# A change to a kernel

A Trainium2 kernel in raw Bass. Each change is traced through the code before it is run; then its result is given, and at the end why.

## The inputs

From the reference program:

~~~python
D_MODEL = 1024
BATCH = 1
SEQ = 256
DEPTH = 2
N_MIXERS = 2
N_RWKV_LAYERS = (DEPTH + 1) // 2
N_DSA_LAYERS = DEPTH // 2
N_META = 16
D_FF = 2816
NORM_EPS = 1e-6
HEAD_DIM = 64
ROPE_DIM = HEAD_DIM // 4
ROPE_THETA = 500000.0
RWKV_HEADS = D_MODEL // HEAD_DIM
D_DECAY_LORA = 64
D_AAA_LORA = 64
D_GATE_LORA = 160
RWKV_LN_EPS = 64e-5
ATT_HEADS = D_MODEL // HEAD_DIM
ATT_KV_HEADS = 4
ATT_GROUP = ATT_HEADS // ATT_KV_HEADS
IDX_HEADS = 8
IDX_DIM = 64
TOPK_MAX = 256
Q_BLOCK = 128
ATT_Q_W = ATT_HEADS * HEAD_DIM
ATT_KV_W = ATT_KV_HEADS * HEAD_DIM
IDX_Q_W = IDX_HEADS * IDX_DIM
ATT_SPLITS = (ATT_Q_W, ATT_Q_W + ATT_KV_W, ATT_Q_W + 2 * ATT_KV_W,
              ATT_Q_W + 2 * ATT_KV_W + IDX_Q_W, ATT_Q_W + 2 * ATT_KV_W + IDX_Q_W + IDX_DIM)
ATT_IN_W = ATT_Q_W + 2 * ATT_KV_W + IDX_Q_W + IDX_DIM + IDX_HEADS
DEPTH_2 = 1
HEAD_DIM_A = 64
N_HEADS_A = 8
WIDTH_A = N_HEADS_A * HEAD_DIM_A
DILATED_BRANCHES = ((128, 1), (512, 4), (2048, 16))
N_HEADS_B = 8
def setup_inputs(seed=0):
    out = dict(first_inputs(seed))
    for name, value in second_inputs(seed + 1).items():
        if name != "x":
            out[name + "_2"] = value
    return out
def setup_inputs(seed=0):
    import zlib
    import numpy as np
    out = dict(_drawn_inputs(seed))
    spreads = {}
    factors = {'rk_w1': 3.436,
     'rk_w2': 3.603,
     'rk_k_k': 3.227,
     'rk_lnx_g': 2.735,
     'at_q_g': 8.0,
     'at_k_g': 8.0,
     'norm_mix_g_2': 3.861,
     'qnorm_a_g_2': 8.0,
     'knorm_a_g_2': 7.873,
     'cq_norm_g_2': 8.0,
     'ckv_norm_g_2': 7.044,
     'qnorm_b_g_2': 8.0,
     'knorm_b_g_2': 8.0,
     'norm_ffn_g_2': 4.856}
    for name, (base, spread) in spreads.items():
        noise = np.random.default_rng([zlib.crc32(name.encode()), seed]).standard_normal(out[name].shape)
        drawn = base * np.exp(spread * noise) if base else spread * noise
        out[name] = __import__('jax').numpy.asarray(drawn.astype(out[name].dtype))
    for name, factor in factors.items():
        out[name] = (out[name] * factor).astype(out[name].dtype)
    return out
~~~

## The kernel

This version passes the check below. Parts that the changes do not touch are left out, as marked.

~~~python
import math
from contextlib import ExitStack, contextmanager
import numpy as np
import concourse.bass as bass
from concourse import mybir
F32 = mybir.dt.float32
F32R = mybir.dt.float32r
I32 = mybir.dt.int32
ALU = mybir.AluOpType
ACT = mybir.ActivationFunctionType
AX = mybir.AxisListType
D = 1024
KC = D // 128
# ... lines 14 to 24 left out
BLK = 96
CH = 32
NCH = 9
NB = 3
TP = NB * BLK
# ... lines 30 to 46 left out
U0, G0, UN, GN, UW = {}, {}, {}, {}, {}
_u = _g = 0
for _name, _n, _m, _w in STAGES:
    U0[_name], G0[_name], UN[_name], GN[_name], UW[_name] = _u, _g, _n, _m, _w
# ... lines 51 to 53 left out
RAW = 4
# ... lines 55 to 70 left out
def shape_constants():
# ... lines 72 to 74 left out
    half = np.arange(128) // 64
# ... lines 76 to 135 left out
class Link:
    def __init__(self, eng, sem):
        self.eng, self.sem, self.n, self.i, self.per = eng, sem, 0, None, 0
    def value(self):
        return self.n if self.i is None else self.i * self.per + self.n
    def do(self, ins):
        ins.then_inc(self.sem, 1)
        self.n += 1
    def sync(self):
        self.eng.wait_ge(self.sem, self.value())
    def __call__(self, ins):
        self.do(ins)
        self.sync()
    @contextmanager
    def loop(self, times, per):
        first = self.n
        with self.eng.Fori(0, times) as i:
            self.i, self.per = i, per
            yield i
            assert self.n - first == per, f"steps {self.n - first}, not {per}"
        self.i = None
        self.n = first + per * times
# ... lines 158 to 184 left out
def build(nc, t):
    ctx = ExitStack()
    with ctx:
        used = [0]
        class Region:
            def __init__(self, start):
                self.here = start
            def __call__(self, name, shape, dtype=F32):
                size = 4 * int(np.prod(shape[1:]))
                x = nc.alloc_sbuf_tensor_at(name, shape, dtype, offset=self.here)
                self.here += (size + 31) // 32 * 32
                used[0] = max(used[0], self.here)
                return x
# ... lines 198 to 203 stand in the diff
        h = keep("h", [128, KC, T])
        ident = keep("ident", [128, 128])
        ones = keep("ones", [128, 128])
        bo64 = keep("bo64", [128, 128])
        vec = keep("vec", [128, NVEC])
        ss = keep("ss", [128, T])
        rstd = keep("rstd", [128, T])
# ... lines 211 to 234 left out
        outt = ff("outt", [128, KC, SEQ])
        rk = Region(after_x1)
        hn = rk("hn", [128, KC, T])
        xx = rk("xx", [128, KC, T])
# ... lines 239 to 244 stand in the diff
        gh = rk("gh", [80, 2, T])
        gh_h = rk("gh_h", [80, 2, T], F32R)
        gh_l = rk("gh_l", [80, 2, T], F32R)
        wend = rk("wend", [128, KC, NCH])
        first = rk("first", [128, KC, NCH])
        R_ = rk("R_", [128, KC, TP])
        K_ = rk("K_", [128, KC, TP])
        V_ = rk("V_", [128, KC, TP])
        A_ = rk("A_", [128, KC, TP])
        B_ = rk("B_", [128, KC, TP])
        w_at = rk.here
        W_ = rk("W_", [128, KC, TP])
        masks = rk("masks", [128, 10, BLK])
# ... lines 258 to 260 left out
        r2 = Region(after_x1)
        wst = r2("wst", [128, KC, TP])
        Wc = r2("Wc", [128, KC, TP])
        ktmp = Region(after_x0)("ktmp", [128, KC, TP])
        kden = Region(arena)("kden", [128, KC, T])
        sc = Region(arena)
        U_ = sc("U_", [96, NB, 512])
# ... lines 268 to 289 stand in the diff
        vt = ds_("vt", [96, NB, 256])
        rot_a = ds_("rot_a", [128, 128])
        cs_a = ds_("cs_a", [128, 2, T])
        cap = ds_("cap", [128, 2, T])
# ... lines 294 to 297 left out
        m8 = ds_("m8", [128, 8])
# ... lines 299 to 338 left out
        PS = ctx.enter_context(nc.psum_tensor("PS", [128, 8, 512], F32))
        s_raw = [sem(f"raw_arrived{i}") for i in range(RAW)]
        s_hi = sem("hi_split")
        s_lo = sem("lo_split")
# ... lines 343 to 357 left out
        s_dve, s_act, s_pool = sem("dve_step"), sem("act_step"), sem("pool_step")
        s_h0 = sem("h_arrived")
        s_const = sem("constants_arrived")
        s_rkc = sem("scan_masks_arrived")
# ... lines 362 to 366 left out
        s_part = sem("part_of_unit")
        s_wa, s_dec = sem("decay_and_a_drained"), sem("decay_ready")
        s_kk, s_kksq, s_kkm, s_kkr = sem("kk_made"), sem("kk_squared"), sem("kk_summed"), sem("kk_root")
        s_rkr, s_bonm, s_bon = sem("bonus_products"), sem("bonus_summed"), sem("bonus_made")
# ... lines 371 to 377 stand in the diff
        s_sam, s_sau, s_dsm, s_s = sem("sa_product"), sem("sa_made"), sem("state_product"), sem("state_made")
        s_ysm, s_yse, s_ym, s_yc = sem("ys_product"), sem("ys_added"), sem("intra_product"), sem("y_added")
        s_mum, s_yc2, s_ysq, s_vm = sem("y_mean"), sem("y_centred"), sem("y_squared"), sem("y_var_sum")
        s_bv, s_bvr = sem("y_var"), sem("y_root")
# ... lines 382 to 397 left out
        after = {"f0": None, "f1": "f2", "f2": None, "f3": None}
        gain = {"f0": norm_col(0, 0), "f1": norm_col(0, 2), "f2": norm_col(1, 0), "f3": norm_col(1, 2)}
        def hv(n, a, b=None):
            b = a + 1 if b is None else b
# ... lines 402 to 407 stand in the diff
            link = Link(sp, None)
            r_arrived, r_split = sp.alloc_register("arrived"), sp.alloc_register("split")
            sp.dma_start(h[:, :, :], t["h0"]).then_inc(s_h0, 16)
            for dst, name in ((ident, "ident"), (ones, "ones"), (bo64, "bo64"), (vec, "vec")):
                sp.dma_start(dst[:, :], t[name]).then_inc(s_const, 16)
            def load(name):
                src, w, u0 = t["w_" + name], UW[name], U0[name]
                def body(us, i):
                    for u in us:
                        U = u0 + u
                        arrived, split = val(16 * (U // RAW), i, 16), val(2 * (U - RAW + 1), i, 8)
                        s = src[u] if i is None else src[bass.ds(i * 4 + u, 1)].rearrange("o p w -> (o p) w")
                        if i is not None:
# ... lines 421 to 426 stand in the diff
                        sp.dma_start(raw[U % RAW][:, 0:w], s).then_inc(s_raw[U % RAW], 16)
                turns(link, UN[name], 4, 0, body, RAW - u0 if u0 < RAW else 0)
            for name, *_ in STAGES:
                load(name)
            sp.wait_ge(s_free, G0["b_ff2"] + 8)
            sp.dma_start(t["out"], outt[:, :, :]).then_inc(s_out, 16)
            sp.wait_ge(s_out, 16)
# ... lines 434 to 439 stand in the diff
                    for u in us:
                        U = u0 + u
                        for q, part in enumerate(halves(w)):
                            pool.wait_ge(s_hi, val(2 * U + q + 1, i, 8))
                            if U >= SPL:
                                pool.wait_ge(s_unit, val(2 * (U - SPL) + q + 1, i, 8))
                            nc.gpsimd.tensor_tensor(wlo[U % SPL][:, part], raw[U % RAW][:, part],
# ... lines 447 to 452 stand in the diff
            for hd in range(16):
                e, g = hd % 2, hd // 4
                for b in range(2):
                    nk = META + 128 * (b + 1)
                    rows = slice(64 * e, 64 * e + 64)
                    vb = [(vt[0:min(BLK, nk - BLK * j), j, g * 64:g * 64 + 64], BLK * j, min(BLK, nk - BLK * j))
                          for j in range(-(-nk // BLK))]
# ... lines 460 to 509 left out
        def _(pe):
            link = Link(pe, None)
            mm = nc.tensor.matmul
# ... lines 513 to 520 left out
            def norm_sum(name, n):
                pe.wait_ge(s_ssa, 8 * (N0[name] + 1))
                mm(PS[:, 6, 0:n], ones[:, :], ss[:, 0:n], start=True, stop=True).then_inc(s_nmm, 1)
            def project(name, n, b, x, norm=None, straight=0):
                def body(us, i):
                    for u in us:
                        U, G = U0[name] + u, G0[name] + u
                        for mi in range(2):
                            pe.wait_ge(s_lo, val(2 * U + mi + 1, i, 8))
# ... lines 530 to 546 left out
            def project_down(name, n, hh, hl, stride, nk, ready):
                half = nk // 2
# ... lines 549 to 596 left out
            def attention(which):
                jobs, j0 = JOBS[which]
                for j in range(len(jobs) + 3):
                    if j < len(jobs):
# ... lines 601 to 603 left out
                        mm(PS[:, j % 2, 0:x["nk"]], x["q"], x["k"], start=True, stop=True).then_inc(s_lgm, 1)
# ... lines 605 to 630 left out
            pe.wait_ge(s_lo, 2 * U + 2)
# ... lines 632 to 639 left out
            pe.wait_ge(s_lo, 2 * U + 2)
# ... lines 641 to 649 left out
            pe.wait_ge(s_lo, 2 * U + 2)
# ... lines 651 to 660 left out
            for c in range(KC):
                if c >= 2:
                    pe.wait_ge(s_kkr, c - 1)
                mm(PS[:, 4 + c % 2, 0:T], bo64[:, :], ktmp[:, c, 0:T], start=True, stop=True).then_inc(s_kkm, 1)
            for c in range(KC):
                pe.wait_ge(s_rkr, c + 1)
# ... lines 667 to 741 stand in the diff
                    if ch:
                        pe.wait_ge(s_s, 8 * half + ch)
                        for p, e in heads:
                            last = mm(PS[r, 3 + e, p * 64:p * 64 + 64],
                                      A_[64 * e:64 * e + 64, 4 * half + p, ch * CH:ch * CH + CH],
                                      S_[ch % 2][64 * e:64 * e + 64, p * 64:p * 64 + 64], start=True, stop=True)
                        last.then_inc(s_sam, 1)
                    if ch < NCH - 1:
                        if ch:
                            pe.wait_ge(s_sau, 8 * half + ch)
# ... lines 752 to 756 left out
                    if ch:
                        if ch > 2:
                            pe.wait_ge(s_yse, 8 * half + ch - 2)
# ... lines 760 to 765 left out
                pe.wait_ge(s_sau, 8 * half + 8)
                for p in range(4):
                    if p >= 2:
                        pe.wait_ge(s_yc, 4 * half + p - 1)
# ... lines 770 to 775 left out
            for c in range(KC):
                if c == 0:
                    pe.wait_ge(s_yc, KC)
                if c >= 2:
                    pe.wait_ge(s_yc2, c - 1)
                mm(PS[:, 4 + c % 2, 0:T], bo64[:, :], K_[:, c, 0:T], start=True, stop=True).then_inc(s_mum, 1)
            for c in range(KC):
# ... lines 783 to 785 left out
                mm(PS[:, 6 + c % 2, 0:T], bo64[:, :], A_[:, c, 0:T], start=True, stop=True).then_inc(s_vm, 1)
            U = U0["g2"]
            pe.wait_ge(s_lo, 2 * U + 2)
# ... lines 789 to 807 left out
            pe.wait_ge(s_lo, 2 * U + 2)
# ... lines 809 to 916 left out
        def _(dve):
# ... lines 918 to 1055 left out
                        step(v.tensor_tensor_reduce(lg[:, c % 2, 0:nk], PS[:, j % 2, 0:nk], x["add"], x["scale"],
                                                    NEG * 100, ALU.add, ALU.max, amx[:, c:c + 1]))
# ... lines 1058 to 1073 left out
            def drain2(name, u, dst, rows=slice(0, 128), n=T):
                U, G = U0[name] + u, G0[name] + u
                dve.wait_ge(s_unit, 2 * (U + 1))
                v.tensor_copy(dst, PS[rows, bank(G):bank(G) + 2, 0:n]).then_inc(s_free, 1)
# ... lines 1078 to 1093 left out
            dve.wait_ge(s_ssa, 8 * N0["rk"] + 8)
# ... lines 1095 to 1101 left out
            def mix(s, which):
# ... lines 1103 to 1107 left out
                if s >= 2:
                    dve.wait_ge(s_unit, 2 * U0[("rk_k", "rk_v", "lora_wa", "lora_g")[s - 2]])
# ... lines 1110 to 1118 left out
            for u in range(4):
                drain2("rk_k", u, K_[:, 2 * u:2 * u + 2, 0:T])
            mix(3, 1)
            for u in range(4):
                drain2("rk_v", u, V_[:, 2 * u:2 * u + 2, 0:T])
# ... lines 1124 to 1137 left out
            for m in range(KC):
# ... lines 1139 to 1141 left out
                else:
                    dve.wait_ge(s_unit, 2 * (U0["wa2"] + 1))
                v.tensor_scalar(W_[:, m, 0:T], PS[:, bank(G), 0:T], col(VEC["w0"] + m), None, ALU.add).then_inc(s_wa, 1)
                v.tensor_scalar(a_g[:, m, :], PS[:, bank(G) + 1, 0:T], col(VEC["a0"] + m), None, ALU.add).then_inc(s_free, 1)
            for c in range(KC):
                v.tensor_scalar(A_[:, c, 0:T], K_[:, c, 0:T], col(VEC["k_k"] + c), None, ALU.mult).then_inc(s_kk, 1)
# ... lines 1148 to 1167 left out
            step(v.scalar_tensor_tensor(A_[:, :, 1:TP], A_[:, :, 1:TP], -1.0, Wc[:, :, 0:TP - 1], ALU.mult, ALU.mult))
            step(v.tensor_copy(A_[:, :, 0:TP:CH], first[:, :, :]))
            step(v.tensor_tensor(R_[:, :, :], R_[:, :, :], Wc[:, :, :], ALU.mult))
            step(v.reciprocal(Wc[:, :, :], Wc[:, :, :]))
            step(v.tensor_tensor(B_[:, :, :], B_[:, :, :], Wc[:, :, :], ALU.mult))
            step(v.tensor_tensor(K_[:, :, :], K_[:, :, :], Wc[:, :, :], ALU.mult))
            for c in range(KC):
# ... lines 1175 to 1230 stand in the diff
                dve.wait_ge(s_yv, 4 * half + 4)
                for ch in range(NCH):
                    b, r = ch // 3, slice(CH * (ch % 3), CH * (ch % 3) + CH)
                    if ch:
                        dve.wait_ge(s_sam, 8 * half + ch)
                        us = U_[r, b, :].rearrange("s (p e i) -> s e p i", e=2, i=64)
                        v.tensor_tensor(us, us, PS[r, 3:5, 0:256].rearrange("s e (p i) -> s e p i", i=64),
                                        ALU.add).then_inc(s_sau, 1)
                    if ch < NCH - 1:
# ... lines 1240 to 1247 left out
                        dve.wait_ge(s_dsm, 8 * half + ch + 1)
                        v.tensor_tensor(new[:, :], add, PS[:, 5, 0:256], ALU.add).then_inc(s_s, 1)
                        dve.wait_ge(s_s, 8 * half + ch + 1)
                    if ch:
                        dve.wait_ge(s_ysm, 8 * half + ch)
# ... lines 1253 to 1255 left out
                dve.wait_ge(s_yse, 8 * half + 8)
                for p in range(4):
                    dve.wait_ge(s_ym, 4 * half + p + 1)
                    c = 4 * half + p
                    v.tensor_tensor(K_[:, c, :], K_[:, c, :], PS[:, p % 2, 0:TP], ALU.add).then_inc(s_yc, 1)
            dve.wait_ge(s_yc, KC)
# ... lines 1262 to 1265 left out
            for c in range(KC):
                dve.wait_ge(s_vm, c + 1)
                v.tensor_scalar(B_[:, c, 0:T], PS[:, 6 + c % 2, 0:T], 1 / HD, LN_EPS, ALU.mult, ALU.add).then_inc(s_bv, 1)
# ... lines 1269 to 1278 left out
            for g in range(4):
# ... lines 1280 to 1282 left out
                else:
                    dve.wait_ge(s_unit, 2 * (U0["g2"] + 1))
                v.tensor_tensor(V_[:, 2 * g:2 * g + 2, 0:T], PS[:, bank(G):bank(G) + 2, 0:T],
                                R_[:, 2 * g:2 * g + 2, 0:T], ALU.mult).then_inc(s_free, 1)
            dve.wait_ge(s_free, G0["g2"] + 4)
# ... lines 1288 to 1298 left out
            for name, c0 in (("at_q", 0), ("at_k", 8), ("at_qi", 12), ("at_tail", 16)):
                for u in range(UN[name]):
                    drain2(name, u, rawq[:, c0 + 2 * u:c0 + 2 * u + 2, :])
# ... lines 1302 to 1304 left out
            v.tensor_copy(vt[0:T - 2 * BLK, 2, :], PS[0:T - 2 * BLK, bank(G) + 1, 0:256]).then_inc(s_free, 1)
# ... lines 1306 to 1312 left out
            for b in range(2):
                nk = META + 128 * (b + 1)
                for hd in range(8):
                    n = b * 8 + hd
                    dve.wait_ge(s_rl, n + 1)
                    if hd == 0:
                        ins = v.tensor_scalar(score[:, b, 0:nk], rel[:, n % 2, 0:nk], wit[:, b, 0:1], None, ALU.mult)
                    else:
                        ins = v.scalar_tensor_tensor(score[:, b, 0:nk], rel[:, n % 2, 0:nk], wit[:, b, hd:hd + 1],
                                                     score[:, b, 0:nk], ALU.mult, ALU.add)
                    ins.then_inc(s_ra, 1)
                    dve.wait_ge(s_ra, n + 1)
            for b in range(2):
                nk = META + 128 * (b + 1)
                step(v.tensor_tensor(taken[0][:, b, 0:nk], score[:, b, 0:nk], cap[:, b, 0:nk], ALU.min))
                for rnd in range(TOPK // 8):
                    src, dst = taken[rnd % 2][:, b, 0:nk], taken[(rnd + 1) % 2][:, b, 0:nk]
# ... lines 1330 to 1373 left out
            for k in range(8):
                dve.wait_ge(s_csq, k + 1)
                n = 0 if k < 6 else 1
                if k in (0, 6):
                    ins = v.tensor_copy(bt[:, n, :], csq[:, k, :])
                else:
                    ins = v.tensor_tensor(bt[:, n, :], bt[:, n, :], csq[:, k, :], ALU.add)
# ... lines 1381 to 1437 left out
        def _(act):
# ... lines 1439 to 1441 left out
            def f(out, in_, func, **kw):
                return a.activation(out, in_, func, **kw)
# ... lines 1444 to 1479 left out
            def residual(name, n, w, units, norm, split):
                def body(js, i):
                    for j in js:
# ... lines 1483 to 1494 left out
                        for q in range(w if split else 0):
# ... lines 1496 to 1498 left out
                            f(xh[0][:, o, 0:n].rearrange("p o n -> p (o n)"), xg[:, j % 2, q, 0:n], ACT.Copy).then_inc(s_xh, 1)
                turns(step, 8 // w, 4, 0, body)
            def split_input(name, b, made, n, chunks=range(KC)):
                for k in chunks:
                    act.wait_ge(s_xm, XM0[name] + k + 1)
                    f(xh[b][:, k, 0:n], made(k), ACT.Copy).then_inc(s_xh, 1)
            def head_norms(which):
                tiles = [x for x in TILES[which] if x["norm"]]
                c0 = NT0[which]
# ... lines 1508 to 1519 left out
            def attention(which):
                jobs, j0 = JOBS[which]
                for j in range(len(jobs) + 4):
# ... lines 1523 to 1530 left out
                    if 0 <= j - 2 < len(jobs):
# ... lines 1532 to 1536 left out
                        if which == "at":
                            short = x["v"][-1][2]
                            f(pts[0:BLK, c % 2, 0:nv - 1, :], PS[0:BLK, 2 + c % 2, 0:(nv - 1) * 128].rearrange(
                                "p (n q) -> p n q", q=128), ACT.Copy).then_inc(s_act, 1)
                            step.n += 1
                            f(pts[0:short, c % 2, nv - 1, :], PS[0:short, 2 + c % 2, (nv - 1) * 128:nv * 128],
                              ACT.Copy).then_inc(s_pte, 1)
                        else:
                            f(pts[:, c % 2, 0:nv, :], PS[:, 2 + c % 2, 0:nv * 128].rearrange("p (n q) -> p n q", q=128),
                              ACT.Copy).then_inc(s_pte, 1)
                    if 0 <= j - 3 < len(jobs):
# ... lines 1548 to 1550 left out
                        f(xh[1][r, x["head"] // 2, 128 * x["b"]:128 * x["b"] + 128], PS[r, 4 + c % 2, 0:128],
                          ACT.Copy).then_inc(s_oh, 1)
            act.dma_start(masks[:, :, :], t["scan"].rearrange("p (k s) -> p k s", s=BLK)).then_inc(s_rkc, 16)
            hi(0)
            act.wait_ge(s_h0, 16)
            for m in range(KC):
# ... lines 1557 to 1560 left out
                f(xh[0][:, m, :], xg[:, (m // 2) % 2, m % 2, :], ACT.Copy).then_inc(s_xh, 1)
# ... lines 1562 to 1564 left out
            def mixed(s):
                if s >= 2:
                    act.wait_ge(s_unit, 2 * U0[("rk_k", "rk_v", "lora_wa", "lora_g")[s - 2]])
# ... lines 1568 to 1580 left out
            f(lh_h[:, :], lh[:, :], ACT.Copy).then_inc(s_lhh, 1)
# ... lines 1582 to 1585 left out
            f(gh_h[:, :, :], gh[:, :, :], ACT.Copy).then_inc(s_ghh, 1)
# ... lines 1587 to 1589 left out
            act.wait_ge(s_free, G0["wa2"] + KC)
            step(f(a_g[:, :, :], a_g[:, :, :], ACT.Sigmoid))
            f(W_[:, :, 0:T], W_[:, :, 0:T], ACT.Exp, scale=-math.exp(-0.5)).then_inc(s_dec, 1)
            act.wait_ge(s_kk, KC)
            f(ktmp[:, :, 0:T], A_[:, :, 0:T], ACT.Square).then_inc(s_kksq, 1)
# ... lines 1595 to 1617 stand in the diff
                f(A_[:, c, 0:T], R_[:, c, 0:T], ACT.Square).then_inc(s_ysq, 1)
            act.wait_ge(s_bv, KC)
            f(B_[:, :, 0:T], B_[:, :, 0:T], ACT.Sqrt).then_inc(s_bvr, 1)
            hi(U0["g2"] + 1)
            for k in range(KC):
                act.wait_ge(s_free, G0["g2"] + k // 2 + 1)
                f(xh[1][:, k, :], V_[:, k, 0:T], ACT.Copy).then_inc(s_xh, 1)
# ... lines 1625 to 1629 left out
            for dst, name in ((rot_a[:, :], "rot_a"), (cs_a[:, :, :], "cs_a"), (cap[:, :, :], "cap")):
                src = t[name] if name == "rot_a" else t[name].rearrange("p (c n) -> p c n", c=2)
                act.dma_start(dst, src).then_inc(s_dsc, 16)
# ... lines 1633 to 1648 left out
            for dst, name in ((causal, "causal"), (rot_b, "rot_b"), (freq, "freq"), (distt, "dist")):
                act.dma_start(dst[:, :], t[name]).then_inc(s_bc, 16)
            act.dma_start(relb[:, :, :], t["relb"]).then_inc(s_bc, 16)
            act.dma_start(posi[:, :], t["pos"].broadcast_to([128, SEQ])).then_inc(s_bc, 16)
# ... lines 1653 to 1708 left out
def layout(inp):
# ... lines 1710 to 1723 left out
    g2 = np.zeros((1, 128, 2, D), np.float32)
# ... lines 1725 to 1771 left out
~~~

## The check

Each version is built for the chip and then run in the instruction-level simulator with its race detector on. The run must end, and the outputs must be finite and agree with the reference within bounds. A version can fail by a data race, a semaphore race, a deadlock, NaN or inf, wrong values, a read of memory that it has not written, or a refusal by the build. The simulator fills memory that was never written with NaN and refuses most reads of bytes that still belong to an earlier tile. The race detector takes semaphore waits and drains, with what follows from them, as order. Queue order serves between TensorE's matmuls and transposes, except in the row-tile case below; on another engine it does not order a compute instruction's write after an earlier compute instruction's read, whatever the distance. It also counts as data races, when nothing orders them, two engines on one PSUM bank and 32-partition quadrant, reads included; two matmuls from different row tiles of one tiling mode into one bank and quadrant; and two Pool instructions in which different Q7 cores both read or both write the same 16 partitions, the cores being counted from each operand's start partition. A wait on an engine's compute instruction covers its earlier compute instructions. Most reads of SBUF or PSUM bytes last written under another tensor's name are refused, padding included.

## Change 1, to the kernel above

~~~diff
--- before.py
+++ after.py
@@ -198,6 +198,7 @@
         def sem(name):
             return ctx.enter_context(nc.semaphore(name))
         keep = Region((nc.sbuf_base + 63) // 32 * 32)
+        keep_at = keep.here
         raw = [keep(f"raw{i}", [128, 2048]) for i in range(RAW)]
         whi = [keep(f"whi{i}", [128, 2048], F32R) for i in range(SPL)]
         wlo = [keep(f"wlo{i}", [128, 2048], F32R) for i in range(SPL)]
@@ -239,6 +240,7 @@
         rk.here = after_x1 + 2 * 4 * KC * TP
         a_g = rk("a_g", [128, KC, T])
         head_end = rk.here
+        lh_at = rk.here
         lh = rk("lh", [128, T])
         lh_h = rk("lh_h", [128, T], F32R)
         lh_l = rk("lh_l", [128, T], F32R)
@@ -268,22 +270,28 @@
         mrb = sc("mrb", [96, 8, TP])
         btok = sc("btok", [96, NB, 512])
         GV = sc("GV", [128, NCH, 256])
-        L_ = [sc(f"L{e}", [96, TP]) for e in range(2)]
-        LT = [sc(f"LT{e}", [96, TP]) for e in range(2)]
-        LM = [sc(f"LM{e}", [96, TP]) for e in range(2)]
-        XX = [sc(f"XX{e}", [96, TP]) for e in range(2)]
-        XT = [sc(f"XT{e}", [96, TP]) for e in range(2)]
-        QQ = [sc(f"QQ{e}", [96, TP]) for e in range(2)]
+        L_ = QQ = [sc(f"L{e}", [96, TP]) for e in range(4)]
+        LT = [sc(f"LT{e}", [96, TP]) for e in range(4)]
+        xx_at = sc.here
+        XX = [sc(f"XX{e}", [96, TP]) for e in range(4)]
+        lm_at = sc.here
+        LM = [sc(f"LM{e}", [96, TP]) for e in range(4)]
+        XT = [sc(f"XT{e}", [96, TP]) for e in range(4)]
         lak = [sc(f"lak{e}", [96, TP]) for e in range(2)]
-        mrk = [sc(f"mrk{e}", [96, TP]) for e in range(2)]
-        atok = sc("atok", [96, NB, 128])
-        ktok = sc("ktok", [96, NB, 128])
-        vtok = sc("vtok", [96, NB, 128])
-        p1 = sc("p1", [96, NB, 128])
-        bh = sc("bh", [128, TP])
-        kh = sc("kh", [128, TP])
-        S_ = [sc(f"S{e}", [128, 256]) for e in range(2)]
-        St = sc("St", [128, 256])
+        in_raw = Region(keep_at + (U0["rk_o"] + 3) % RAW * 8192)
+        mrk_at = in_raw.here
+        mrk = [in_raw(f"mrk{e}", [96, TP]) for e in range(4)]
+        lak += [in_raw(f"lak{e}", [96, TP]) for e in range(2, 4)]
+        atok = [sc(f"atok{e}", [96, NB, 128]) for e in range(2)]
+        ktok = [sc("ktok0", [96, NB, 128]), Region(rk.here)("ktok1", [96, NB, 128])]
+        in_lh = Region(lh_at)
+        vtok = [in_lh(f"vtok{e}", [96, NB, 128]) for e in range(2)]
+        in_lm, in_mrk, in_xx = Region(lm_at), Region(mrk_at), Region(xx_at)
+        p1 = [in_lm(f"p1{e}", [96, NB, 128]) for e in range(2)]
+        bh = [in_mrk(f"bh{e}", [128, TP]) for e in range(2)]
+        kh = [in_mrk(f"kh{e}", [128, TP]) for e in range(2)]
+        S_ = [in_xx(f"S{e}", [128, 256]) for e in range(2)]
+        St = in_xx("St", [128, 256])
         assert sc.here <= head_end, (sc.here, head_end)
         ds_ = Region(after_x1)
         rawq = ds_("rawq", [128, 18, T])
@@ -371,7 +379,8 @@
         s_bk, s_tr = sem("pair_ready"), sem("transposed")
         s_tka, s_tkd = sem("tokens_major_act"), sem("tokens_major_dve")
         s_gm, s_gr = sem("gram_product"), sem("gram_masked")
-        s_lm, s_q, s_qc, s_xt = sem("level_ready"), sem("level_q"), sem("level_q_copied"), sem("level_update")
+        s_lm, s_q, s_qc, s_xt = sem("level_mask"), sem("level_q"), sem("level_q_copied"), sem("level_update")
+        s_scan, s_xd = sem("scan_inputs"), sem("level_added")
         s_p1, s_p1c, s_um, s_ue = sem("lak_v"), sem("lak_v_copied"), sem("u_product"), sem("u_copied")
         s_ztm, s_zt, s_yvm, s_yv = sem("z_product"), sem("z_copied"), sem("yv_product"), sem("yv_copied")
         s_gvm, s_gv = sem("gamma_product"), sem("gamma_copied")
@@ -402,6 +411,10 @@
             return h[:, a:b, T - n:T]
         def bank(G):
             return 2 * (G % 2)
+        def mask(k):
+            return masks[0:BLK, k, :].unsqueeze(1).broadcast_to([BLK, NB, BLK])
+        def blocks(x):
+            return x.rearrange("p (b t) -> p b t", b=NB)
         block = ctx.enter_context(nc.Block())
         @block.sync
         def _(sp):
@@ -421,6 +434,8 @@
                             sp.reg_mov(r_arrived, arrived)
                             sp.reg_mov(r_split, split)
                             arrived, split = r_arrived, r_split
+                        if name == "rk_o" and u == 3:
+                            sp.wait_ge(s_yc, KC)
                         if U >= RAW:
                             sp.wait_ge(s_raw[U % RAW], arrived)
                             sp.wait_ge(s_lo, split)
@@ -434,6 +449,34 @@
         @block.gpsimd
         def _(pool):
             link = Link(pool, None)
+            def scan_part():
+                step = Link(pool, s_pool)
+                tt = nc.gpsimd.tensor_tensor
+                pool.wait_ge(s_lo, 2 * (U0["g2"] + 1))
+                pool.wait_ge(s_rkc, 16)
+                pool.wait_ge(s_scan, 1)
+                for q in range(4):
+                    for pp in range(2):
+                        if q and pp == 0:
+                            pool.wait_ge(s_yvm, 2 * q)
+                        for n, (dst, src) in enumerate(((bh[pp], B_), (kh[pp], K_))):
+                            ins = tt(dst[:, :].rearrange("p (n t) -> p n t", t=CH),
+                                     src[:, 2 * q + pp, :].rearrange("p (n t) -> p n t", t=CH),
+                                     wend[:, 2 * q + pp, :].unsqueeze(2).broadcast_to([128, NCH, CH]), ALU.mult)
+                            ins.then_inc(s_bk, 1)
+                    for e in range(4):
+                        pool.wait_ge(s_gr, 20 * q + 5 * e + 2)
+                        step.do(tt(blocks(XX[e][:, :]), blocks(L_[e][:, :]), mask(3), ALU.mult))
+                        step.do(tt(blocks(XT[e][:, :]), blocks(LT[e][:, :]), mask(4), ALU.mult))
+                        step.sync()
+                        tt(blocks(XX[e][:, :]), blocks(XX[e][:, :]), mask(9), ALU.add).then_inc(s_pool, 1)
+                        tt(blocks(XT[e][:, :]), blocks(XT[e][:, :]), mask(9), ALU.add).then_inc(s_pool, 1)
+                        step.n += 2
+                        tt(blocks(LM[e][:, :]), blocks(LT[e][:, :]), mask(5), ALU.mult).then_inc(s_lm, 1)
+                    for lv in range(1, 4):
+                        for e in range(4):
+                            pool.wait_ge(s_q, 16 * q + 4 * (lv - 1) + e + 1)
+                            tt(blocks(LM[e][:, :]), blocks(LT[e][:, :]), mask(5 + lv), ALU.mult).then_inc(s_lm, 1)
             for name, n, _m, w in STAGES:
                 u0 = U0[name]
                 def body(us, i):
@@ -447,6 +490,8 @@
                                                     whi[U % SPL][:, part].bitcast(F32), ALU.subtract
                                                     ).then_inc(s_lo, 1)
                 turns(link, n, 4, 0, body)
+                if name == "g2":
+                    scan_part()
         HB = {f"f{i}": FC * i for i in range(4)}
         def dsa_jobs():
             out = []
@@ -667,75 +712,89 @@
                 if c >= 2:
                     pe.wait_ge(s_bon, c - 1)
                 mm(PS[:, 4 + c % 2, 0:T], bo64[:, :], ktmp[:, c, 0:T], start=True, stop=True).then_inc(s_bonm, 1)
+            def bl(b):
+                return slice(b * BLK, b * BLK + BLK)
+            def tk(e):
+                return slice(64 * e, 64 * e + 64)
+            def per_block(out, left, right):
+                for e in range(2):
+                    for b in range(NB):
+                        last = mm(out(e, b), left(e, b), right(e, b), start=True, stop=True)
+                return last
             for half in range(2):
-                for p in range(4):
-                    c = 4 * half + p
-                    pe.wait_ge(s_bk, c + 1)
-                    for n, src in enumerate((A_[:, c, :], bh[:, :], kh[:, :], V_[:, c, :])):
-                        for b in range(NB):
-                            last = nc.tensor.transpose(PS[0:BLK, n, b * 128:b * 128 + 128],
-                                                       src[:, b * BLK:b * BLK + BLK], ident[:, :])
-                        last.then_inc(s_tr, 1)
-                    for n in range(10):
-                        e, ty = n // 5, n % 5
-                        r = slice(64 * e, 64 * e + 64)
-                        if n == 4:
-                            pe.wait_ge(s_tka, 2 * c + 2)
-                            pe.wait_ge(s_tkd, 2 * c + 2)
+                for q in (2 * half, 2 * half + 1):
+                    c0 = 2 * q
+                    if q:
+                        for s in (s_zt, s_gv, s_yv, s_ue):
+                            pe.wait_ge(s, c0)
+                        if q == 2:
+                            pe.wait_ge(s_yc, 4)
+                    for pp in range(2):
+                        c = c0 + pp
+                        pe.wait_ge(s_bk, 2 * c + 2)
+                        for n, src in enumerate((A_[:, c, :], bh[pp][:, :], kh[pp][:, :], V_[:, c, :])):
+                            for b in range(NB):
+                                last = nc.tensor.transpose(PS[0:BLK, 4 * pp + n, b * 128:b * 128 + 128],
+                                                           src[:, bl(b)], ident[:, :])
+                            last.then_inc(s_tr, 1)
+                    for n in range(20):
+                        c, e, ty = c0 + n // 10, n // 5 % 2, n % 5
+                        if n in (0, 4):
+                            pe.wait_ge(s_tka, 2 * (c0 + n // 4) + 2)
+                            pe.wait_ge(s_tkd, 2 * (c0 + n // 4) + 2)
                         if n >= 8:
-                            pe.wait_ge(s_gr, 10 * c + n - 7)
+                            pe.wait_ge(s_gr, 20 * q + n - 7)
                         left = (B_, A_, K_, B_, K_)[ty]
                         right = (A_, B_, A_, R_, R_)[ty]
                         for b in range(NB):
-                            bl = slice(b * BLK, b * BLK + BLK)
-                            last = mm(PS[0:BLK, (4 + n) % 8, bl], left[r, c, bl], right[r, c, bl],
+                            last = mm(PS[0:BLK, n % 8, bl(b)], left[tk(e), c, bl(b)], right[tk(e), c, bl(b)],
                                       start=True, stop=True)
                         last.then_inc(s_gm, 1)
+                    pe.wait_ge(s_gr, 20 * q + 20)
                     for lv in range(4):
-                        for e in range(2):
-                            pe.wait_ge(s_lm, (c * 5 + lv) * 2 + e + 1)
+                        for e in range(4):
+                            pe.wait_ge(s_lm, 16 * q + 4 * lv + e + 1)
+                            if lv:
+                                pe.wait_ge(s_xd, 16 * q + 4 * (lv - 1) + e + 1)
                             for b in range(NB):
-                                bl = slice(b * BLK, b * BLK + BLK)
-                                last = mm(PS[0:BLK, e, bl], LM[e][:, bl], XX[e][:, bl], start=True, stop=True)
+                                last = mm(PS[0:BLK, e, bl(b)], LM[e][:, bl(b)], XX[e][:, bl(b)], start=True, stop=True)
                             last.then_inc(s_q, 1)
-                        for e in range(2):
-                            pe.wait_ge(s_qc, (c * 4 + lv) * 2 + e + 1)
+                        for e in range(4):
+                            pe.wait_ge(s_qc, 16 * q + 4 * lv + e + 1)
+                            if lv < 3:
+                                for b in range(NB):
+                                    mm(PS[0:BLK, 4 + e, bl(b)], XT[e][:, bl(b)], QQ[e][:, bl(b)], start=True, stop=True)
                             for b in range(NB):
-                                bl = slice(b * BLK, b * BLK + BLK)
-                                if lv < 3:
-                                    mm(PS[0:BLK, 2 + e, bl], XT[e][:, bl], QQ[e][:, bl], start=True, stop=True)
-                            for b in range(NB):
-                                bl = slice(b * BLK, b * BLK + BLK)
-                                last = mm(PS[0:BLK, 4 + e, bl], QQ[e][:, bl], XT[e][:, bl], start=True, stop=True)
+                                last = mm(PS[0:BLK, e, bl(b)], QQ[e][:, bl(b)], XT[e][:, bl(b)], start=True, stop=True)
                             last.then_inc(s_xt, 1)
-                    pe.wait_ge(s_lm, (c * 5 + 4) * 2 + 2)
-                    def per_block(out, left, right):
-                        for e in range(2):
-                            for b in range(NB):
-                                last = mm(out(e, b), left(e, b), right(e, b), start=True, stop=True)
-                        return last
-                    def bl(b):
-                        return slice(b * BLK, b * BLK + BLK)
-                    def tk(e):
-                        return slice(64 * e, 64 * e + 64)
-                    per_block(lambda e, b: PS[0:BLK, 6, b * 128 + 64 * e:b * 128 + 64 * e + 64],
-                              lambda e, b: lak[e][:, bl(b)], lambda e, b: vtok[:, b, tk(e)]).then_inc(s_p1, 1)
-                    per_block(lambda e, b: PS[tk(e), 0, bl(b)],
-                              lambda e, b: atok[:, b, tk(e)], lambda e, b: XT[e][:, bl(b)]).then_inc(s_ztm, 1)
-                    per_block(lambda e, b: PS[tk(e), 1, bl(b)],
-                              lambda e, b: vtok[:, b, tk(e)], lambda e, b: mrk[e][:, bl(b)]).then_inc(s_yvm, 1)
-                    for ch in range(NCH):
-                        b, r = ch // 3, slice(CH * (ch % 3), CH * (ch % 3) + CH)
-                        for e in range(2):
-                            last = mm(PS[tk(e), 2 + ch % 3, b * 64:b * 64 + 64], ktok[r, b, tk(e)], vtok[r, b, tk(e)],
-                                      start=True, stop=True)
-                    last.then_inc(s_gvm, 1)
-                    pe.wait_ge(s_p1c, c + 1)
-                    per_block(lambda e, b: PS[0:BLK, 7, b * 128 + 64 * e:b * 128 + 64 * e + 64],
-                              lambda e, b: XT[e][:, bl(b)], lambda e, b: p1[:, b, tk(e)]).then_inc(s_um, 1)
+                    pe.wait_ge(s_xd, 16 * q + 16)
+                    for pp in range(2):
+                        per_block(lambda e, b: PS[0:BLK, pp, b * 128 + 64 * e:b * 128 + 64 * e + 64],
+                                  lambda e, b: lak[2 * pp + e][:, bl(b)], lambda e, b: vtok[pp][:, b, tk(e)]).then_inc(s_p1, 1)
+                    for pp in range(2):
+                        per_block(lambda e, b: PS[tk(e), 2 + pp, bl(b)],
+                                  lambda e, b: atok[pp][:, b, tk(e)], lambda e, b: XT[2 * pp + e][:, bl(b)]).then_inc(s_ztm, 1)
+                    for pp in range(2):
+                        per_block(lambda e, b: PS[tk(e), 4 + pp, bl(b)],
+                                  lambda e, b: vtok[pp][:, b, tk(e)], lambda e, b: mrk[2 * pp + e][:, bl(b)]).then_inc(s_yvm, 1)
+                    for pp in range(2):
+                        pe.wait_ge(s_p1c, c0 + pp + 1)
+                        per_block(lambda e, b: PS[0:BLK, 6 + pp, b * 128 + 64 * e:b * 128 + 64 * e + 64],
+                                  lambda e, b: XT[2 * pp + e][:, bl(b)], lambda e, b: p1[pp][:, b, tk(e)]).then_inc(s_um, 1)
+                    for pp in range(2):
+                        pe.wait_ge(s_zt, c0 + pp + 1)
+                        if pp:
+                            pe.wait_ge(s_yv, c0 + 2)
+                        for ch in range(NCH):
+                            b, r = ch // 3, slice(CH * (ch % 3), CH * (ch % 3) + CH)
+                            for e in range(2):
+                                last = mm(PS[tk(e), 3 * pp + ch % 3, b * 64:b * 64 + 64], ktok[pp][r, b, tk(e)],
+                                          vtok[pp][r, b, tk(e)], start=True, stop=True)
+                        last.then_inc(s_gvm, 1)
                 heads = [(p, e) for p in range(4) for e in range(2)]
                 pe.wait_ge(s_ue, 4 * half + 4)
                 pe.wait_ge(s_zt, 4 * half + 4)
+                pe.wait_ge(s_gv, 4 * half + 4)
                 for ch in range(NCH):
                     b, r0 = ch // 3, CH * (ch % 3)
                     r = slice(r0, r0 + CH)
@@ -1175,56 +1234,37 @@
                 dve.wait_ge(s_bonm, c + 1)
                 v.tensor_tensor(bonus[:, c, :], PS[:, 4 + c % 2, 0:T], V_[:, c, 0:T], ALU.mult).then_inc(s_bon, 1)
             dve.wait_ge(s_bon, KC)
+            v.memset(m8[:, :], 0.0).then_inc(s_scan, 1)
             dve.wait_ge(s_rkc, 16)
-            def mask(k):
-                return masks[0:BLK, k, :].unsqueeze(1).broadcast_to([BLK, NB, BLK])
-            def blocks(x):
-                return x.rearrange("p (b t) -> p b t", b=NB)
+            dve.wait_ge(s_lo, 2 * (U0["g2"] + 1))
             for half in range(2):
-                for p in range(4):
-                    c = 4 * half + p
-                    if c:
-                        dve.wait_ge(s_zt, c)
-                        dve.wait_ge(s_gv, c)
-                        dve.wait_ge(s_yv, c)
-                        dve.wait_ge(s_ue, c)
-                    for n, (dst, src) in enumerate(((bh, B_), (kh, K_))):
-                        ins = v.tensor_tensor(dst[:, :].rearrange("p (n t) -> p n t", t=CH),
-                                              src[:, c, :].rearrange("p (n t) -> p n t", t=CH),
-                                              wend[:, c, :].unsqueeze(2).broadcast_to([128, NCH, CH]), ALU.mult)
-                        if n:
-                            ins.then_inc(s_bk, 1)
-                        else:
-                            step(ins)
-                    for n, dst in enumerate((ktok, vtok)):
-                        dve.wait_ge(s_tr, 4 * c + 3 + n)
-                        v.tensor_copy(dst[:, :, :], PS[0:BLK, 2 + n, 0:384].rearrange("p (b f) -> p b f", b=NB)).then_inc(s_tkd, 1)
-                    for n in range(10):
+                for q in (2 * half, 2 * half + 1):
+                    c0 = 2 * q
+                    for pp in range(2):
+                        for n, dst in enumerate((ktok[pp], vtok[pp])):
+                            dve.wait_ge(s_tr, 4 * (c0 + pp) + 3 + n)
+                            v.tensor_copy(dst[:, :, :], PS[0:BLK, 4 * pp + 2 + n, 0:384].rearrange("p (b f) -> p b f", b=NB)
+                                          ).then_inc(s_tkd, 1)
+                    for n in range(20):
                         e, ty = n // 5, n % 5
-                        dst = (LT[e][:, :], L_[e][:, :], lak[e][:, :], mrb[:, 2 * p + e, :], mrk[e][:, :])[ty]
-                        dve.wait_ge(s_gm, 10 * c + n + 1)
-                        v.tensor_tensor(blocks(dst), blocks(PS[0:BLK, (4 + n) % 8, 0:TP]), mask((0, 1, 0, 2, 2)[ty]),
+                        dst = (LT[e][:, :], L_[e][:, :], lak[e][:, :], mrb[:, 4 * (q % 2) + e, :], mrk[e][:, :])[ty]
+                        dve.wait_ge(s_gm, 20 * q + n + 1)
+                        v.tensor_tensor(blocks(dst), blocks(PS[0:BLK, n % 8, 0:TP]), mask((0, 1, 0, 2, 2)[ty]),
                                         ALU.mult).then_inc(s_gr, 1)
-                    dve.wait_ge(s_gr, 10 * c + 10)
-                    for e in range(2):
-                        for dst, src, mk in ((XX, L_, 3), (XT, LT, 4)):
-                            step(v.tensor_tensor(blocks(dst[e][:, :]), blocks(src[e][:, :]), mask(mk), ALU.mult))
-                            step(v.tensor_tensor(blocks(dst[e][:, :]), blocks(dst[e][:, :]), mask(9), ALU.add))
-                        v.tensor_tensor(blocks(LM[e][:, :]), blocks(LT[e][:, :]), mask(5), ALU.mult).then_inc(s_lm, 1)
                     for lv in range(4):
-                        for e in range(2):
-                            dve.wait_ge(s_xt, (c * 4 + lv) * 2 + e + 1)
+                        for e in range(4):
+                            dve.wait_ge(s_xt, 16 * q + 4 * lv + e + 1)
                             if lv < 3:
-                                step(v.tensor_tensor(XX[e][:, :], XX[e][:, :], PS[0:BLK, 2 + e, 0:TP], ALU.add))
-                                step(v.tensor_tensor(XT[e][:, :], XT[e][:, :], PS[0:BLK, 4 + e, 0:TP], ALU.add))
-                                v.tensor_tensor(blocks(LM[e][:, :]), blocks(LT[e][:, :]), mask(6 + lv), ALU.mult).then_inc(s_lm, 1)
-                            else:
-                                v.tensor_tensor(XT[e][:, :], XT[e][:, :], PS[0:BLK, 4 + e, 0:TP], ALU.add).then_inc(s_lm, 1)
-                    dve.wait_ge(s_yvm, c + 1)
-                    v.tensor_copy(K_[:, c, :], PS[:, 1, 0:TP]).then_inc(s_yv, 1)
-                    dve.wait_ge(s_um, c + 1)
-                    v.tensor_copy(U_[:, :, p * 128:p * 128 + 128],
-                                  PS[0:BLK, 7, 0:384].rearrange("p (b f) -> p b f", b=NB)).then_inc(s_ue, 1)
+                                step.do(v.tensor_tensor(XX[e][:, :], XX[e][:, :], PS[0:BLK, 4 + e, 0:TP], ALU.add))
+                            v.tensor_tensor(XT[e][:, :], XT[e][:, :], PS[0:BLK, e, 0:TP], ALU.add).then_inc(s_xd, 1)
+                    for pp in range(2):
+                        dve.wait_ge(s_yvm, c0 + pp + 1)
+                        v.tensor_copy(K_[:, c0 + pp, :], PS[:, 4 + pp, 0:TP]).then_inc(s_yv, 1)
+                    for pp in range(2):
+                        dve.wait_ge(s_um, c0 + pp + 1)
+                        p = 2 * (q % 2) + pp
+                        v.tensor_copy(U_[:, :, p * 128:p * 128 + 128],
+                                      PS[0:BLK, 6 + pp, 0:384].rearrange("p (b f) -> p b f", b=NB)).then_inc(s_ue, 1)
                 q4 = slice(4 * half, 4 * half + 4)
                 dve.wait_ge(s_gv, 4 * half + 4)
                 dve.wait_ge(s_ue, 4 * half + 4)
@@ -1595,23 +1635,28 @@
             for c in range(KC):
                 act.wait_ge(s_kkm, c + 1)
                 f(kden[:, c, :], PS[:, 4 + c % 2, 0:T], ACT.Sqrt).then_inc(s_kkr, 1)
-            for half in range(2):
-                for p in range(4):
-                    c = 4 * half + p
-                    for n, dst in enumerate((atok[:, :, :], btok[:, :, p * 128:p * 128 + 128])):
-                        act.wait_ge(s_tr, 4 * c + n + 1)
-                        f(dst, PS[0:BLK, n, 0:384].rearrange("p (b f) -> p b f", b=NB), ACT.Copy).then_inc(s_tka, 1)
-                    for lv in range(4):
-                        for e in range(2):
-                            act.wait_ge(s_q, (c * 4 + lv) * 2 + e + 1)
-                            f(QQ[e][:, :], PS[0:BLK, e, 0:TP], ACT.Copy).then_inc(s_qc, 1)
-                    act.wait_ge(s_p1, c + 1)
-                    f(p1[:, :, :], PS[0:BLK, 6, 0:384].rearrange("p (b f) -> p b f", b=NB), ACT.Copy).then_inc(s_p1c, 1)
-                    act.wait_ge(s_ztm, c + 1)
-                    f(A_[:, c, :], PS[:, 0, 0:TP], ACT.Copy).then_inc(s_zt, 1)
-                    act.wait_ge(s_gvm, c + 1)
+            for q in range(4):
+                c0 = 2 * q
+                for pp in range(2):
+                    p = 2 * (q % 2) + pp
+                    for n, dst in enumerate((atok[pp][:, :, :], btok[:, :, p * 128:p * 128 + 128])):
+                        act.wait_ge(s_tr, 4 * (c0 + pp) + n + 1)
+                        f(dst, PS[0:BLK, 4 * pp + n, 0:384].rearrange("p (b f) -> p b f", b=NB), ACT.Copy).then_inc(s_tka, 1)
+                for lv in range(4):
+                    for e in range(4):
+                        act.wait_ge(s_q, 16 * q + 4 * lv + e + 1)
+                        f(QQ[e][:, :], PS[0:BLK, e, 0:TP], ACT.Copy).then_inc(s_qc, 1)
+                for pp in range(2):
+                    act.wait_ge(s_p1, c0 + pp + 1)
+                    f(p1[pp][:, :, :], PS[0:BLK, pp, 0:384].rearrange("p (b f) -> p b f", b=NB), ACT.Copy).then_inc(s_p1c, 1)
+                for pp in range(2):
+                    act.wait_ge(s_ztm, c0 + pp + 1)
+                    f(A_[:, c0 + pp, :], PS[:, 2 + pp, 0:TP], ACT.Copy).then_inc(s_zt, 1)
+                for pp in range(2):
+                    p = 2 * (q % 2) + pp
+                    act.wait_ge(s_gvm, c0 + pp + 1)
                     f(GV[:, :, p * 64:p * 64 + 64].rearrange("q (b j) i -> q j b i", j=3),
-                      PS[:, 2:5, 0:192].rearrange("q j (b i) -> q j b i", i=64),
+                      PS[:, 3 * pp:3 * pp + 3, 0:192].rearrange("q j (b i) -> q j b i", i=64),
                       ACT.Copy).then_inc(s_gv, 1)
             for c in range(KC):
                 act.wait_ge(s_yc2, c + 1)
~~~

### Trace

1. Hunks in diff order.
- `keep_at` and `lh_at` record two addresses.
- Scratch: L_/QQ become one list of 4. LT, XX, LM, XT become 4 each. mrk and lak[2:4] move into a raw slot, vtok into lh, ktok1 to `rk.here`, p1 into LM, bh/kh into mrk, S_/St into XX.
- Semaphores s_scan and s_xd are added. `mask` and `blocks` are hoisted.
- SP: load rk_o u=3 waits s_yc 8.
- Pool: `scan_part` after g2 builds bh/kh, XX, XT, LM.
- PE: two pairs per q, all eight banks.
- DVE: a memset of m8 signals s_scan; bh/kh, the XX/XT start and LM leave DVE.
- ACT: drains regrouped by q.

2. Space under `assert sc.here <= head_end`. Old, from L_ on: 12 x 1152 + 4 x 1152 (lak, mrk) + 4 x 1536 + 2 x 1152 + 3 x 1024 = 29952. New: 20 x 1152 + 2 x 1152 + 2 x 1536 + 1536 = 29952. The sum is equal, so the assert holds. The total including ktok1 (+1536 at `rk.here`) cannot be formed.

3. Raw slot: (U0[rk_o]+3)%4 is the slot of unit U0[rk_o]-1, which is g2 if the hidden stage table follows the name order. mrk 4608 + lak 2304 = 6912 of 8192 bytes. Is g2's raw data finished with? Pool waits `s_lo, 2 * (U0["g2"] + 1)`, and each lo split waited s_hi, so both readers are done. DVE waits the same s_lo. The next DMA there waits `s_yc, KC`, after all PE reads. That ACT splits g2 before the scan is in hidden lines; `hi(U0["g2"] + 1)` after the scan is the following unit, which agrees.

4. bh/kh over mrk: four tensors of 1152 exactly cover mrk. Pool at q=1 waits s_yvm 2, at q=3 waits 6, so mrk was read. DVE writes mrk only after s_gm, which follows the transposes. PE waits s_bk 2c+2: pair 0 needs 2, pair 7 needs 16; Pool makes two per pair.

5. Gram products: n=0 waits s_tka/s_tkd 2c0+2 (banks 0-3 drained), n=4 waits 2c0+4 (banks 4-7). n=8 waits s_gr 20q+1, n=19 waits 20q+12, each the drain of n-8. Then `s_gr, 20 * q + 20` frees every bank.

6. Levels. Pool s_lm: 4 + 3 x 4 = 16 per q; PE asks 16q+4lv+e+1. Pool rewrites LM[e] after s_q 16q+4(lv-1)+e+1, when PE has read it. PE writes bank e at lv=1 after s_xd 16q+e+1; bank 4+e is drained by the earlier XX add on DVE. Bank e is reused inside a level after s_qc. Is XX's unsynced `step.do` seen by PE? The s_xd wait on the later XT add covers it.
L_[e] as QQ[e]: Pool reads L_[e] before s_lm for e, PE waits that, then ACT overwrites after s_q. At q+1 DVE writes L_ after s_gm, behind PE's reads.

7. Pool in-place adds: `step.sync()` sees 2, 6, 10 ..., as `step.n += 2` follows the first pair of ops. All SBUF operands; every partition start is 0, so each core stays on its own partitions. The printed Pool block has no other user of s_pool.

8. Tail banks: p1 in 0,1; zt in 2,3; yv in 4,5; U in 6,7. GV pp=0 writes banks 0-2 after both s_p1c waits and s_zt c0+1. pp=1 writes 3-5 after s_zt and s_yv c0+2. Next q waits all four drains at c0; q=2 adds s_yc 4. The state chain waits s_ue, s_zt, s_gv. ACT issues p1, zt, gv in the order PE needs, so no cycle appears.

9. Aliases p1/LM, S_/XX, vtok/lh: p1 takes 3072 of 4608 and is written after s_p1, behind the last LM read. LM is rewritten whole at q+1 after s_gr. S_ and St take 3072 of XX; XX is rewritten at q=2 behind PE's s_yc 4. vtok takes 3072 of 3264, and lh's products ended with wa2. Names are fully rewritten before reads.

10. The remaining write is `v.memset(m8[:, :], 0.0).then_inc(s_scan, 1)`. Who owns m8's bytes at that time? m8 belongs to `ds_ = Region(after_x1)`, the later stage's map, over rk's live one. From after_x1, T=272: rawq 19584; vt to 22656; rot_a to 23168; cs_a to 25344; cap to 27520; then four hidden lines, then m8.
The rk map: a_g from 18432 to 27136; lh, lh_h, lh_l to 30400; gh to 32576; gh_h to 34752; gh_l to 36928; wend to 37216; first to 37504; R_, K_ and so on after that.

11. Where does m8 land? The DSA code uses score, rel, taken[0], taken[1] with shapes consistent with [128, 2, T] (2176 each), and wit [128, 2, 8] (64). If those are the four hidden lines, m8 starts at 27520 + 4 x 2176 + 64 = 36288, inside gh_l (chunk 1, columns 112-119). Without rel it is 34112, in gh_h. More hidden bytes reach wend or R_. Only about 5 KiB or less of hidden tensors would leave it in lh or dead gh.

12. Is gh_h/gh_l alive? They are made before the scan (`f(gh_h...)` on s_ghh), while PE handles g2 after the s_vm products: `U = U0["g2"]`, `pe.wait_ge(s_lo, 2 * U + 2)`. The g2 operand lines are hidden, but 80-row halves of the 160-wide gate are what g2 multiplies. Nothing rewrites gh_l between. PE would then read bytes last written under m8's name, with order in place, so a refused read comes before any value comparison.

13. Weighing: counts, banks and aliases of the new scan close. The one write without an owner at that time is m8's, and the likeliest layout puts it on the live gate input. The exact offset is in hidden lines, so this is probable, not certain. Forecast: a read of bytes that belong to another tensor, at g2; otherwise a pass.

Verdict before the run: it reads memory that it has not written, or goes out of bounds (chance of passing: 40 in 100).

### Result

The version read memory that it had not written, or went out of bounds.

~~~text
RuntimeError: Attempt to read data for sbuf tensor gh_l_90 (id: 47) accessed memory that's potentially conflicting with
  - m8_163 (line 194, 
~~~

## Trying a fix

Steps 10 to 12 found this: `gh_l_90` is read after `m8_163` was written over it by `v.memset(m8[:, :], 0.0)`; the message is cut after "(line 194, ". Pool needs only an order, and `s_bon` at `KC` supplies it without a write.

~~~diff
--- before.py
+++ after.py
@@ -381,5 +381,5 @@
         s_gm, s_gr = sem("gram_product"), sem("gram_masked")
         s_lm, s_q, s_qc, s_xt = sem("level_mask"), sem("level_q"), sem("level_q_copied"), sem("level_update")
-        s_scan, s_xd = sem("scan_inputs"), sem("level_added")
+        s_xd = sem("level_added")
         s_p1, s_p1c, s_um, s_ue = sem("lak_v"), sem("lak_v_copied"), sem("u_product"), sem("u_copied")
         s_ztm, s_zt, s_yvm, s_yv = sem("z_product"), sem("z_copied"), sem("yv_product"), sem("yv_copied")
@@ -455,5 +455,5 @@
                 pool.wait_ge(s_lo, 2 * (U0["g2"] + 1))
                 pool.wait_ge(s_rkc, 16)
-                pool.wait_ge(s_scan, 1)
+                pool.wait_ge(s_bon, KC)
                 for q in range(4):
                     for pp in range(2):
@@ -1235,5 +1235,4 @@
                 v.tensor_tensor(bonus[:, c, :], PS[:, 4 + c % 2, 0:T], V_[:, c, 0:T], ALU.mult).then_inc(s_bon, 1)
             dve.wait_ge(s_bon, KC)
-            v.memset(m8[:, :], 0.0).then_inc(s_scan, 1)
             dve.wait_ge(s_rkc, 16)
             dve.wait_ge(s_lo, 2 * (U0["g2"] + 1))
~~~

The only printed write under `m8` before g2 is gone. The eighth `s_bon` increment belongs to the last DVE bonus instruction, after the `B_` and `K_` products, so Pool's wait covers them as `s_scan` did. No space or scan count moves. The risks are an `s_bon` use in left-out lines and a later fault in the aliases or rk_o load that the early stop hid. A pass is more likely. Chance of passing: 83 in 100.

The patched version passed the check.

The run confirms the cause: with the `m8` write gone and Pool waiting on `s_bon`, the refused read is gone and no second fault showed in the simulator. The patched version was not run on a chip. The patch cures the fault and gives up nothing of the change, since the memset stood right behind the DVE's wait for the same count. The forecast's risk that left-out lines also use `s_bon` did not materialise as a failure.

## Why change 1 failed

The check's own rule decides: most reads of bytes last written under another tensor's name are refused, and this read of `gh_l` was. Before the change the DVE made `bh` and `kh` itself, behind `dve.wait_ge(s_bon, KC)`, so no signal to Pool and no early write to `m8` were needed.

A chip would be harmed: by the code, up to eight words in each of `gh_l`'s 80 partitions become zero before use, which drops the low-order part of some gate inputs. How far the output would move was not run.

The trace in hindsight. Step 10 decided it by asking who owns `m8`'s bytes at the memset; steps 11 and 12 followed it to `gh_l` and its late read. Recounted: 27520 + 4 x 2176 + 64 = 36288, which lies 1536 bytes into `gh_l`. Steps 10 to 12 hold as far as the printed lines and the message reach.

Step 11's exact offset rested on a guess at four left-out lines, and step 12 on left-out g2 operand lines. The message settles both doubts as to the tensor, though not the exact columns. The patched version's pass fits the closings of steps 2 to 9 in the simulator. The trace named no second fault.

To carry over. When a change adds or moves a write, even a dummy one that only carries a semaphore increment, add up the target's byte range in its own region map and compare it with every tensor of the overlapping maps that is still to be read before it is written anew.
